# A change to a kernel

A Trainium2 kernel in raw Bass. Each change is traced through the code before it is run; then its result is given, and at the end why.

## The inputs

From the reference program:

~~~python
D_MODEL = 1024
BATCH = 1
SEQ = 1024
DEPTH = 1
DEC_BATCH = 8
DEC_SEQ = 16
PAST_LEN = 128
CHUNK = 64
W_A = 512
CONV_A_WIDTH = 3
N_HEADS = 4
HEAD_K = 128
HEAD_V = 128
W_QK = N_HEADS * HEAD_K
W_VV = N_HEADS * HEAD_V
W_QKV = 2 * W_QK + W_VV
CONV_QKV_WIDTH = 4
D_FF = 4 * D_MODEL
IN_SIZES = (W_A, W_A, W_A, W_QKV, W_VV, N_HEADS, N_HEADS, D_MODEL, D_MODEL)
IN_WIDTH = 3 * W_A + W_QKV + W_VV + 2 * N_HEADS + 2 * D_MODEL
EPS = 1e-6
kernel_name = "hybrid_stream_gconv_gdn_step"
_drawn_inputs = setup_inputs
def setup_inputs(seed: int = 0) -> dict:
    key = jax.random.key(seed)
    ks = jax.random.split(key, 24)
    f32 = jnp.float32
    nrm = lambda k, s, sc: jax.random.normal(k, s, f32) * sc
    dt = jnp.exp(jax.random.uniform(ks[10], (DEPTH, N_HEADS), f32, np.log(1e-3), np.log(1e-1)))
    return {
        "x_prompt": nrm(ks[0], (BATCH, SEQ, D_MODEL), 1.0),
        "x_sample": nrm(ks[1], (DEC_BATCH, DEC_SEQ, D_MODEL), 1.0),
        "state_conv_a": nrm(ks[2], (DEPTH, DEC_BATCH, CONV_A_WIDTH - 1, W_A), 1.0),
        "state_conv_qkv": nrm(ks[3], (DEPTH, DEC_BATCH, CONV_QKV_WIDTH - 1, W_QKV), 1.0),
        "state_delta": nrm(ks[4], (DEPTH, DEC_BATCH, N_HEADS, HEAD_K, HEAD_V), HEAD_K ** -0.5),
        "norm1_g": 1.0 + nrm(ks[5], (DEPTH, D_MODEL), 0.02),
        "w_in": nrm(ks[6], (DEPTH, D_MODEL, IN_WIDTH), D_MODEL ** -0.5),
        "conv_a_w": nrm(ks[7], (DEPTH, CONV_A_WIDTH, W_A), CONV_A_WIDTH ** -0.5),
        "w_a_out": nrm(ks[8], (DEPTH, W_A, D_MODEL), W_A ** -0.5),
        "conv_qkv_w": nrm(ks[9], (DEPTH, CONV_QKV_WIDTH, W_QKV), CONV_QKV_WIDTH ** -0.5),
        "a_log": jnp.log(jax.random.uniform(ks[11], (DEPTH, N_HEADS), f32, 1.0, 16.0)),
        "dt_bias": dt + jnp.log(-jnp.expm1(-dt)),
        "onorm_g": 1.0 + nrm(ks[12], (DEPTH, HEAD_V), 0.02),
        "w_b_out": nrm(ks[13], (DEPTH, W_VV, D_MODEL), W_VV ** -0.5),
        "w_o": nrm(ks[14], (DEPTH, D_MODEL, D_MODEL), D_MODEL ** -0.5),
        "norm2_g": 1.0 + nrm(ks[15], (DEPTH, D_MODEL), 0.02),
        "w_up": nrm(ks[16], (DEPTH, D_MODEL, D_FF), D_MODEL ** -0.5),
        "w_down": nrm(ks[17], (DEPTH, D_FF, D_MODEL), D_FF ** -0.5),
        "final_g": 1.0 + nrm(ks[18], (D_MODEL,), 0.02),
    }
def setup_inputs(seed=0):
    import zlib
    import numpy as np
    out = dict(_drawn_inputs(seed))
    spreads = {}
    factors = {'onorm_g': 8.0, 'norm2_g': 3.423, 'final_g': 2.896}
    for name, (base, spread) in spreads.items():
        noise = np.random.default_rng([zlib.crc32(name.encode()), seed]).standard_normal(out[name].shape)
        drawn = base * np.exp(spread * noise) if base else spread * noise
        out[name] = __import__('jax').numpy.asarray(drawn.astype(out[name].dtype))
    for name, factor in factors.items():
        out[name] = (out[name] * factor).astype(out[name].dtype)
    return out
~~~

## The kernel

This version passes the check below. Parts that the changes do not touch are left out, as marked.

~~~python
from contextlib import ExitStack
import numpy as np
import concourse.bass as bass
from concourse import mybir
ACT = mybir.ActivationFunctionType
ALU = mybir.AluOpType
F32 = mybir.dt.float32
F32R = mybir.dt.float32r
P = 128
D = 1024
KD = D // P
ROWS_P, STREAMS, SLEN = 1024, 8, 16
# ... lines 13 to 15 left out
NW = ROWS // NT
WA = 512
TA = WA // P
H = 4
WQKV = 1536
# ... lines 21 to 83 left out
        ps = stack.enter_context(nc.psum_tensor("ps", [P, 8, 512], F32))
# ... lines 85 to 112 left out
class Builder:
    def __init__(self, nc, stack, ps, at, mem, con, vec, ba, stat, half, hist_q, hist_a, xn_hi, xn_lo,
                 rows, qkv, ident, ones):
        self.nc, self.stack, self.ps, self.at, self.mem = nc, stack, ps, at, mem
# ... lines 117 to 120 left out
    def sems(self, *names):
        self.n_sems += 1
        made = [self.nc.alloc_semaphore(name=f"{n}_{self.n_sems}") for n in names]
# ... lines 124 to 140 left out
    def front(self, table, norm1_g, norm2_g, conv_qkv_w, conv_a_w, onorm_g, state_conv_qkv, state_conv_a,
              x_prompt, x_sample, w_in, a_log, dt_bias):
        nc, ps, stat = self.nc, self.ps, self.stat
        L, S0 = padded(4)
        A = L - 3
# ... lines 146 to 168 left out
        squared, mean, rooted, scaled_ok, turned, n_hi, n_lo = self.sems(
# ... lines 170 to 179 left out
        self.z_out = z_out = self.sems(*(f"z_out{f}" for f in range(H)))
# ... lines 181 to 185 left out
        bank = lambda f, g: nth[f, g] % 4
# ... lines 187 to 196 left out
        with nc.Block() as block:
            @block.sync
            def _(sp):
# ... lines 200 to 235 left out
                for f in range(H):
                    sp.wait_ge(z_evac, NT * (f + 1))
                    sp.dma_start(self.z_store[f], z_sb[f % 2]).then_inc(z_out[f], 16)
            @block.scalar
            def _(act):
# ... lines 241 to 246 left out
                def rounded(r):
                    act.wait_ge(turned, r + 1)
# ... lines 249 to 346 left out
            def _(pool):
# ... lines 348 to 351 left out
                for r in range(RT):
                    pool.wait_ge(mean, r + 1)
                    nc.gpsimd.tensor_tensor(stat[:, 2, r:r + 1], stat[:, 1, r:r + 1], self.half[:, 0:1],
                                            ALU.pow).then_inc(rooted, 1)
            @block.vector
            def _(dve):
# ... lines 358 to 361 left out
                def scale(r):
                    if r == 0:
                        dve.wait_ge(gain_in, 16)
                    if r >= 2:
                        dve.wait_ge(turned, r - 1)
                    dve.wait_ge(rooted, r + 1)
# ... lines 368 to 472 left out
                for f in range(H):
                    if f + 2 < H:
                        rest(TQ + f + 2)
                    if f >= 2:
                        dve.wait_ge(z_out[f - 2], 16)
# ... lines 478 to 482 left out
            def _(pe):
                def turn(r):
# ... lines 485 to 490 left out
                    last.then_inc(turned, 1)
# ... lines 492 to 543 left out
                for tile in range(2, TZ):
# ... lines 545 to 552 left out
                    if tile == 7:
                        pe.wait_ge(gate_dve, 20)
                        mm, con = nc.tensor.matmul, self.con
# ... lines 556 to 588 left out
    def delta(self, state_delta, p_delta, s_delta, conv_prompt, conv_sample):
# ... lines 590 to 595 left out
        for n in range(2):
            b = {k: small(f"{k}{n}", H, P) for k in ("dec", "ft", "egb", "kt", "vp", "pt", "ti", "tt")}
            b["qkg"] = small(f"qkg{n}", 2, H, P)
            b["qg"], b["kg"] = b["qkg"][:, 0, :, :], b["qkg"][:, 1, :, :]
            b["ww"], b["on"] = b["ti"], b["vp"]
# ... lines 601 to 603 left out
        state, sd, junk = small("state", H, P), small("sd", H, P), small("junk", H, P)
        lanes[0]["yy"], lanes[1]["yy"] = small("yy0", H, P), small("yy1", H + 1, P // 2)
        assert t[0] <= self.mem.h + RT * D * 4 - 4864
        self.delta_lanes(self.gates, self.egls, s_all, state, sd, junk, lanes, state_delta, p_delta, s_delta,
                         conv_prompt, conv_sample)
    def delta_lanes(self, v, egls, s_all, state, sd, junk, lanes, state_delta, p_delta, s_delta,
                    conv_prompt, conv_sample):
        nc, ps, con, qkv = self.nc, self.ps, self.con, self.qkv
        SAMPLE = RT - 1
        gain = self.vec[:, V_ON:V_ON + 1]
        signals = ("ngc", "sg", "gb", "kk", "pq", "ktr", "vtr", "dif", "dec", "egb", "kks", "fm", "ft", "pt", "kt", "vp",
                   "kg", "qg", "x", "yy", "t0", "tr", "tt", "tt6", "p", "ti", "fin", "tl", "ks", "rr", "u", "ww", "o", "s",
                   "sq", "osq", "f", "on", "otr", "oout", "ksq", "kn", "sigma", "k4", "vr", "qtr", "qsq", "qn")
        sem = [dict(zip(signals, self.sems(*(f"{s}{n}_done" for s in signals)))) for n in range(2)]
        tails_turned, tails_out, tails_stored, yy_cleared = self.sems("tails_turned", "tails_out", "tails_stored", "yy_cleared")
        M_TAIL = 3 * (1 + STREAMS)
        tails = self.at("state_rows", [M_TAIL, WQKV], F32, self.mem.t + 2 * 10 * 2048)
        state_done, sd_done, s_in, sv_made, sv_kept, wx_done, s_halves, s_decayed, s_out, stored = self.sems(
            "state_done", "sd_done", "s_in", "sv_made", "sv_kept", "wx_done", "s_halves", "s_decayed", "s_out", "stored")
        SV_BANKS, CHANGE_BANKS = (2, 7), (4, 6, 0, 2)
        HP, TOP = P // 2, LEVELS - 1
        bank = lambda n: ps[:, n, :].rearrange("p (h c) -> p h c", c=P)
# ... lines 626 to 629 left out
        part = lambda which, n: qkv[:, which * H:(which + 1) * H, n * P:(n + 1) * P]
# ... lines 631 to 633 left out
        per_row = lambda name, n: v[name][:, n, :, None].to_broadcast([P, H, P])
        table = lambda col, n: con[:, None, col + kind(n) * P:col + (kind(n) + 1) * P].to_broadcast([P, H, P])
        whole = lambda l: con[:, None, C_LEV + (l > 0) * P:C_LEV + ((l > 0) + 1) * P].to_broadcast([P, H, P])
        level = lambda l: con[:, None, C_HALF + (l - 1) * HP:C_HALF + l * HP].to_broadcast([P, H, HP])
# ... lines 638 to 643 stand in the diff
            @block.sync
            def _(sp):
                sp.wait_ge(tails_out, 1)
                sp.dma_start(conv_prompt.rearrange("l b t c -> (l b t) c"), tails[0:3, :]).then_inc(tails_stored, 16)
                sp.dma_start(conv_sample.rearrange("l s t c -> (l s t) c"), tails[3:M_TAIL, :]).then_inc(tails_stored, 16)
# ... lines 649 to 651 left out
                sp.wait_ge(state_done, RT - 1)
                sp.dma_start(p_delta[0, 0].rearrange("h k v -> k h v"), state[:, :, :]).then_inc(stored, 16)
# ... lines 654 to 656 left out
                sp.wait_ge(stored, 16 * (H + 1))
                for f in range(H):
                    sp.wait_ge(self.z_out[f], 16)
# ... lines 660 to 684 stand in the diff
                        mul(s_all[:, h, :, :], s_all[:, h, :, :], egls[:, :, h:h + 1].to_broadcast([P, STREAMS, P])
                            ).then_inc(s_decayed, 1)
                def rooted(n):
                    b, s, c, _ = of(n)
# ... lines 689 to 709 stand in the diff
                copy = nc.scalar.copy
                def exps(n):
                    b, s, c, z = of(n)
                    act.wait_ge(s["dif"], c + 1)
                    nc.scalar.activation(b["dec"][:, :, :], b["dec"][:, :, :], ACT.Exp).then_inc(s["dec"], 1)
                def grown(n):
                    b, s, c, z = of(n)
                    if c:
                        act.wait_ge(s["kg"], c)
                        act.wait_ge(s["qg"], c)
                    nc.scalar.activation(b["egb"][:, :, :], bank(z + 2), ACT.Exp).then_inc(s["egb"], 1)
                def turned(n):
                    b, s, c, z = of(n)
                    act.wait_ge(s["tr"], c + 1)
                    copy(b["tt"][:, :, :], bank(z + 2)).then_inc(s["tt6"], 1)
                def taken(n, l):
                    b, s, c, z = of(n)
                    if l < last_level(n):
                        act.wait_ge(s["p"], 5 * c + l)
                        copy(even(b["ti"], l), blocks(bank(z + 1)[:, :, 0:HP], l)).then_inc(s["ti"], 1)
# ... lines 730 to 736 stand in the diff
                    for h in range(H):
                        nc.scalar.activation(junk[:, h, :], bank(z + 1)[:, h, :], ACT.Square,
                                             accum_out=v["osum"][:, n, h:h + 1]).then_inc(s["sq"], 1)
                def key_squares(n):
                    b, s, c, z = of(n)
# ... lines 742 to 761 stand in the diff
                def keys(n):
                    b, s, c, z = of(n)
                    if c:
# ... lines 765 to 774 left out
                def back(n):
                    b, s, c, z = of(n)
                    act.wait_ge(s["otr"], c + 1)
                    nc.scalar.activation(part(0, n), bank(z + 3), ACT.Copy, scale=gain).then_inc(s["oout"], 1)
                def stream_products(x):
                    act.wait_ge(sv_made, x + 1)
                    copy(qkv[:, 2 * H:2 * H + 2, 2 * x * P:2 * (x + 1) * P],
                         ps[:, SV_BANKS[x], :].rearrange("p (w c) -> p w c", w=2)).then_inc(sv_kept, 1)
                key_squares(0)
# ... lines 784 to 820 stand in the diff
                back(SAMPLE - 1)
                back(SAMPLE)
            @block.vector
            def _(dve):
                tensor = nc.vector.tensor_tensor
                def differences(n):
                    b, s, c, z = of(n)
                    dve.wait_ge(s["ngc"], c + 1)
                    dve.wait_ge(s["gb"], c + 1)
                    tensor(b["dec"][:, :, :], bank(z + 2), b["dec"][:, :, :], ALU.add).then_inc(s["dif"], 1)
                def scaled_keys(n):
                    b, s, c, z = of(n)
                    dve.wait_ge(s["sg"], c + 1)
                    dve.wait_ge(s["kk"], c + 1)
                    tensor(b["ft"][:, :, :], bank(z), b["ft"][:, :, :], ALU.mult).then_inc(s["kks"], 1)
                def decayed(n):
                    b, s, c, z = of(n)
                    dve.wait_ge(s["dec"], c + 1)
                    dve.wait_ge(s["kks"], c + 1)
                    tensor(b["ft"][:, :, :], b["ft"][:, :, :], b["dec"][:, :, :], ALU.mult).then_inc(s["fm"], 1)
                def factors(n):
                    b, s, c, z = of(n)
                    dve.wait_ge(s["fm"], c + 1)
                    tensor(b["ft"][:, :, :], idb, b["ft"][:, :, :], ALU.subtract).then_inc(s["ft"], 1)
                def queries(n):
                    b, s, c, z = of(n)
                    dve.wait_ge(s["pq"], c + 1)
                    tensor(b["pt"][:, :, :], bank(z + 1), b["dec"][:, :, :], ALU.mult).then_inc(s["pt"], 1)
                def key_norms(n):
                    b, s, c, z = of(n)
                    dve.wait_ge(s["ksq"], H * (c + 1))
# ... lines 852 to 859 left out
                def values(n):
                    b, s, c, z = of(n)
                    dve.wait_ge(s["vr"], c + 1)
                    dve.wait_ge(s["vtr"], c + 1)
                    tensor(b["vp"][:, :, :], bank(z + 3), per_row("vr", n), ALU.mult).then_inc(s["vp"], 1)
# ... lines 865 to 870 stand in the diff
                def turned(n, l):
                    b, s, c, z = of(n)
                    if l <= last_level(n):
                        dve.wait_ge(s["ti"], 5 * c + l - 1)
                        nc.vector.transpose(flat(b["tt"]), flat(b["ti"])).then_inc(s["tt"], 1)
                def masked(n, l):
                    b, s, c, z = of(n)
                    if l <= last_level(n):
                        dve.wait_ge(s["x"], TOP * c + l)
                        if n == SAMPLE and l == last_level(n):
                            tensor(b["yy"][:, :, :], bank(z), whole(l), ALU.mult).then_inc(s["yy"], 1)
                        else:
                            tensor(blocks(packed(b["yy"]), l), even(bank(z), l), blocks(level(l), l), ALU.mult).then_inc(s["yy"], 1)
                def solved(n):
                    b, s, c, z = of(n)
                    dve.wait_ge(s["fin"], c + 1)
                    if n == SAMPLE:
                        nc.vector.tensor_copy(b["tt"][:, :, :], bank(z + 1)).then_inc(s["tl"], 1)
                    else:
                        nc.vector.tensor_copy(b["tt"][0:HP, :, HP:P], bank(z + 1)[0:HP, :, HP:P]).then_inc(s["tl"], 1)
                def rest(n):
                    b, s, c, z = of(n)
                    dve.wait_ge(s["ks"], (n + 1) // 2 if n % 2 else n // 2)
# ... lines 894 to 896 left out
                def weighted(n):
                    b, s, c, z = of(n)
                    dve.wait_ge(s["u"], c + 1)
                    tensor(b["ww"][:, :, :], bank(z), per_row("sigma", n), ALU.mult).then_inc(s["ww"], 1)
                def carry(n):
                    b, s, c, z = of(n)
                    dve.wait_ge(s["s"], c + 1)
                    if n:
                        dve.wait_ge(sd_done, n)
                        tensor(state[:, :, :], bank(z + 2), sd[:, :, :], ALU.add).then_inc(state_done, 1)
                    else:
                        nc.vector.tensor_copy(state[:, :, :], bank(z + 2)).then_inc(state_done, 1)
                def mean(n):
                    b, s, c, z = of(n)
                    dve.wait_ge(s["qsq"], H * (c + 1))
                    nc.vector.tensor_scalar(v["q_eps"][:, n, :], v["qsum"][:, n, :], 4 * EPS, P * EPS, ALU.add, ALU.mult
                                            ).then_inc(s["qn"], 1)
                    dve.wait_ge(s["sq"], H * (c + 1))
# ... lines 915 to 917 left out
                def spread(h):
                    ww = lanes[SAMPLE % 2]["ww"]
                    tensor(qkv[:, H + h, 0:STREAMS * P].rearrange("p (s c) -> p s c", c=P),
                           ww[:, h, None, :].to_broadcast([P, STREAMS, P]),
                           con[:, C_SEQ:C_SEL, None].to_broadcast([P, STREAMS, P]), ALU.mult).then_inc(wx_done, 1)
# ... lines 923 to 927 left out
                        tensor(s_all[:, h, 4 * x:4 * x + 4, :], s_all[:, h, 4 * x:4 * x + 4, :], bank(CHANGE_BANKS[j % 4]),
                               ALU.add).then_inc(s_out, 1)
# ... lines 930 to 982 stand in the diff
                mean(SAMPLE - 1)
                dve.wait_ge(sem[SAMPLE % 2]["ww"], SAMPLE // 2 + 1)
                dve.wait_ge(sem[1]["kg"], SAMPLE // 2)
                spread(0)
                spread(1)
                mean(SAMPLE)
                spread(2)
                spread(3)
# ... lines 991 to 993 left out
            def _(pe):
                mm, turn = nc.tensor.matmul, nc.tensor.transpose
                def spread(n):
                    b, s, c, z = of(n)
                    if n >= 2:
                        pe.wait_ge(state_done, n - 1)
                    for h in range(H):
                        last = turn(bank(z + 2)[:, h, :], v["gc"][:, n, h:h + 1].to_broadcast([P, P]), self.ident)
                    last.then_inc(s["gb"], 1)
                def key_products(n):
                    b, s, c, z = of(n)
                    for h in range(H):
                        last = mm(bank(z)[:, h, :], part(1, n)[:, h, :], part(1, n)[:, h, :], start=True, stop=True)
                    last.then_inc(s["kk"], 1)
                def query_products(n):
                    b, s, c, z = of(n)
                    if c:
                        pe.wait_ge(s["on"], H * c)
                    for h in range(H):
                        last = mm(bank(z + 1)[:, h, :], part(1, n)[:, h, :], part(0, n)[:, h, :], start=True, stop=True)
                    last.then_inc(s["pq"], 1)
                def turn_keys(n):
                    b, s, c, z = of(n)
                    if n == 2:
                        pe.wait_ge(s["qsq"], H)
                    elif c:
                        pe.wait_ge(s["rr"], c if n % 2 else c - 1)
                    for h in range(H):
                        last = turn(bank(z + 3)[:, h, :], part(1, n)[:, h, :], self.ident)
                    last.then_inc(s["ktr"], 1)
                def turn_values(n):
                    b, s, c, z = of(n)
                    if c:
                        pe.wait_ge(s["oout"], c)
                    else:
                        pe.wait_ge(s["ksq"], H)
                        pe.wait_ge(s["kt"], H)
                    for h in range(H):
                        last = turn(bank(z + 3)[:, h, :], part(2, n)[:, h, :], self.ident)
                    last.then_inc(s["vtr"], 1)
                def turn_queries(n):
                    b, s, c, z = of(n)
                    pe.wait_ge(s["vp"], c + 1)
                    for h in range(H):
                        last = turn(bank(z + 3)[:, h, :], part(0, n)[:, h, :], self.ident)
                    last.then_inc(s["qtr"], 1)
                def level_begin(n, l):
                    b, s, c, z = of(n)
                    if l > last_level(n):
                        return
                    if l == 1:
# ... lines 1045 to 1057 stand in the diff
                        return
                    if l == 1:
                        pe.wait_ge(s["pt"], c + 1)
                    if l == TOP:
                        pe.wait_ge(s["tt6"], c + 1)
                    else:
                        pe.wait_ge(s["tt"], 5 * c + l)
                    pe.wait_ge(s["yy"], 6 * c + l)
                    if l < last_level(n):
                        if l == 1 and c == 0:
                            pe.wait_ge(yy_cleared, 2)
                        for h in range(H):
                            last = mm(bank(z + 1)[:, h, :], b["tt"][:, h, :], flat(b["yy"])[:, h * HP:h * HP + P],
                                      start=True, stop=True)
                        last.then_inc(s["p"], 1)
                    elif n == SAMPLE:
                        for h in range(H):
                            last = mm(bank(z + 1)[:, h, :], b["yy"][:, h, :], b["tt"][:, h, :], start=True, stop=True)
                        last.then_inc(s["fin"], 1)
                    else:
                        for h in range(H):
                            last = mm(bank(z + 1)[:, h, :], flat(b["yy"])[:, h * HP:h * HP + P], b["tt"][:, h, :],
                                      start=True, stop=True)
                        last.then_inc(s["fin"], 1)
                def state_rows(n):
                    b, s, c, z = of(n)
                    pe.wait_ge(s["kg"], c + 1)
                    pe.wait_ge(s["qsq"], H * (c + 1))
                    pe.wait_ge(state_done, n)
                    for h in range(H):
                        last = mm(bank(z + 3)[:, h, :], b["kg"][:, h, :], state[:, h, :], start=True, stop=True)
                    last.then_inc(s["ks"], 1)
                def stream_products(x):
                    b, s, c, z = of(SAMPLE)
                    if x == 0:
                        pe.wait_ge(s["kg"], c + 1)
                        pe.wait_ge(s["qg"], c + 1)
                        pe.wait_ge(s_in, 16 * H)
                    else:
                        pe.wait_ge(sem[1]["rr"], SAMPLE // 2)
                    out = ps[:, SV_BANKS[x], :].rearrange("p (w h c) -> p w h c", w=2, h=2)
                    for h in range(2):
                        for r in range(STREAMS):
                            rows = slice(r * SLEN, (r + 1) * SLEN)
                            last = mm(out[:, :, h, rows], s_all[:, 2 * x + h, r, :], b["qkg"][:, :, 2 * x + h, rows],
                                      start=True, stop=True)
                    last.then_inc(sv_made, 1)
                def stream_key_rows():
# ... lines 1106 to 1109 left out
                    last.then_inc(s["ks"], 1)
                def stream_query_rows():
                    b, s, c, z = of(SAMPLE)
                    for h in range(H):
                        mm(bank(z + 1)[:, h, :], sv(0, h), self.ident, start=(h == 0), stop=False)
                def solve(n):
                    b, s, c, z = of(n)
                    pe.wait_ge(s["tl"], c + 1)
                    if n:
                        pe.wait_ge(s["rr"], (n + 1) // 2 if n % 2 else n // 2)
                    for h in range(H):
                        last = mm(bank(z)[:, h, :], b["tt"][:, h, :], b["vp"][:, h, :], start=True, stop=True)
                    last.then_inc(s["u"], 1)
                def state_part(n):
# ... lines 1124 to 1126 left out
                    pe.wait_ge(s["qg"], c + 1)
                    for h in range(H):
                        mm(bank(z + 1)[:, h, :], b["qg"][:, h, :], state[:, h, :], start=(h == 0), stop=False)
                def output(n):
                    b, s, c, z = of(n)
                    pe.wait_ge(s["ww"], c + 1)
                    for h in range(H):
                        last = mm(bank(z + 1)[:, h, :], b["pt"][:, h, :], b["ww"][:, h, :], start=(n == 0),
                                  stop=(n == 0 or h == H - 1))
                    last.then_inc(s["o"], 1)
                def new_state(n):
                    b, s, c, z = of(n)
                    pe.wait_ge(s["kt"], H * (c + 1))
                    for h in range(H):
                        last = mm(bank(z + 2)[:, h, :], b["kt"][:, h, :], b["ww"][:, h, :], start=True, stop=True)
                    last.then_inc(s["s"], 1)
                def new_streams(h):
                    b, s, c, z = of(SAMPLE)
                    pe.wait_ge(wx_done, h + 1)
                    if h == 0:
                        pe.wait_ge(state_done, SAMPLE)
                        pe.wait_ge(s["kt"], H * (c + 1))
                    for x in range(2):
# ... lines 1150 to 1152 left out
                        mm(ps[:, CHANGE_BANKS[j % 4], :], b["kt"][:, h, :], qkv[:, H + h, x * 512:(x + 1) * 512],
                           start=True, stop=True).then_inc(s_halves, 1)
                def turn_output(n):
                    b, s, c, z = of(n)
                    pe.wait_ge(s["on"], H * (c + 1))
                    if valid(n + 2):
                        pe.wait_ge(s["ksq"], H * (c + 2))
                        pe.wait_ge(s["kt"], H * (c + 2))
                    for h in range(H):
                        last = turn(bank(z + 3)[:, h, :], b["on"][:, h, :], self.ident)
                    last.then_inc(s["otr"], 1)
# ... lines 1164 to 1225 stand in the diff
                output(SAMPLE)
                new_streams(0)
                turn_output(SAMPLE - 1)
# ... lines 1229 to 1232 left out
    def middle(self, w_in, w_b_out, w_a_out, a_prompt, a_sample):
        nc, ps = self.nc, self.ps
        L, S0 = padded(3)
        A = L - 2
# ... lines 1237 to 1253 left out
        for col, first in ((COL_GB, True), (0, None), (COL_GA, False)):
            if first is None:
                UNITS += [(kind, f) for f in range(TA) for kind in ("C", "X", "B")]
            else:
                for i in range(KD // 2):
                    UNITS += [("gb" if first else "ga", 2 * i), ("gb" if first else "ga", 2 * i + 1),
                              ("yb" if first else "ya", i)]
# ... lines 1261 to 1263 left out
        for u, (kind, m) in enumerate(UNITS):
            tiles = (2 * m, 2 * m + 1) if kind in ("yb", "ya") else (m,)
            THIRDS += [(u, tile, g) for tile in tiles for g in range(NT)]
            if (kind, m) == ("ga", 0):
                THIRDS.append((u, "tails", 0))
        nth = {x: n for n, x in enumerate(THIRDS)}
        last_third = {u: n for n, (u, tile, _) in enumerate(THIRDS) if tile != "tails"}
        by_act = lambda n: UNITS[THIRDS[n][0]][0] in ("gb", "ga", "C") and THIRDS[n][1] != "tails"
# ... lines 1272 to 1279 left out
        done_at = [sum(tile != "tails" for _, tile, _ in THIRDS[:n + 1]) for n in range(len(THIRDS))]
        unit_of = {x: n for n, x in enumerate(UNITS)}
        bank = lambda u, tile, g: nth[u, tile, g] % 8
# ... lines 1283 to 1287 left out
        cleared, hist, conv, a_hi, a_lo, summed, tails_turned, tails_stored = self.sems(
# ... lines 1289 to 1300 left out
        with nc.Block() as block:
            @block.sync
            def _(sp):
# ... lines 1304 to 1320 left out
                for u in range(2, NU):
                    load(u)
                    if u == unit_of["ya", 0] + 1:
                        sp.wait_ge(dve_evac, evac[nth[unit_of["ga", 0], "tails", 0]])
# ... lines 1325 to 1328 left out
            def _(act):
# ... lines 1330 to 1374 left out
            def _(dve):
# ... lines 1376 to 1442 left out
                for u in range(NU):
# ... lines 1444 to 1456 left out
                    if u == unit_of["ga", 0]:
                        dve.wait_ge(a_lo, TA)
                        dve.wait_ge(tails_turned, 1)
                        nc.vector.tensor_copy(back[:, :], ps[0:18, nth[u, "tails", 0] % 8, :]).then_inc(dve_evac, 1)
            @block.tensor
            def _(pe):
                for n, (u, tile, g) in enumerate(THIRDS):
# ... lines 1464 to 1466 left out
                    if tile == "tails":
# ... lines 1468 to 1470 left out
                        last.then_inc(tails_turned, 1)
# ... lines 1472 to 1480 left out
                    ks = 4 if y else KD
# ... lines 1482 to 1487 left out
    def close(self, w_o, x_prompt, x_sample, norm2_g, w_up, w_down, final_g, y_prompt, y_sample):
        nc, ps, stat = self.nc, self.ps, self.stat
# ... lines 1490 to 1509 left out
        gain_in, mix_hi, mix_lo, wo_done, added, squared, mean, rooted, scaled_ok = self.sems(
            "gain_in", "mix_hi", "mix_lo", "wo_done", "added", "squared", "mean", "rooted", "scaled_ok")
        wo_freed, turned, n_hi, n_lo = self.sems("wo_freed", "turned", "n_hi", "n_lo")
# ... lines 1513 to 1526 left out
        with nc.Block() as block:
            @block.sync
            def _(sp):
# ... lines 1530 to 1569 left out
            def _(act):
# ... lines 1571 to 1587 left out
                def rounded(r):
                    act.wait_ge(turned, r + 1)
# ... lines 1590 to 1647 left out
            def _(pool):
                for r in range(RT):
                    pool.wait_ge(mean, r + 1)
                    nc.gpsimd.tensor_tensor(stat[:, 2, r:r + 1], stat[:, 1, r:r + 1], self.half[:, 0:1],
                                            ALU.pow).then_inc(rooted, 1)
# ... lines 1653 to 1657 left out
            def _(dve):
# ... lines 1659 to 1667 left out
                def add_x(r):
# ... lines 1669 to 1672 left out
                    for half in range(2):
                        part = rows[:, r, half * 512:(half + 1) * 512]
                        dve.wait_ge(wo_done, 2 * r + half + 1)
                        nc.vector.tensor_tensor(part, ps[:, 2 * (r % 2) + half, :], part, ALU.add).then_inc(added, 1)
# ... lines 1677 to 1680 left out
                def scale(r):
                    if r == 0:
                        dve.wait_ge(gain_in, 16)
                    else:
                        dve.wait_ge(turned, r)
                    dve.wait_ge(rooted, r + 1)
# ... lines 1687 to 1694 left out
                def hidden_third(c, g):
                    part = relu_t[:, g * NW:(g + 1) * NW]
                    dve.wait_ge(relu_done, 6 * c + 4 + g)
                    nc.vector.tensor_tensor(part, part, part, ALU.mult).then_inc(relu_sq, 1)
# ... lines 1699 to 1710 left out
                def add(c, n, r, half):
                    part = rows[:, r, half * 512:(half + 1) * 512]
                    dve.wait_ge(down_done, 2 * RT * c + (n + 1))
                    nc.vector.tensor_tensor(part, ps[:, 6 + n % 2, :], part, ALU.add).then_inc(summed, 1)
# ... lines 1715 to 1776 left out
            def _(pe):
# ... lines 1778 to 1785 left out
                def turn(r):
# ... lines 1787 to 1792 left out
                    last.then_inc(turned, 1)
# ... lines 1794 to 1907 left out
~~~

## The check

Each version is built for the chip and then run in the instruction-level simulator with its race detector on. The run must end, and the outputs must be finite and agree with the reference within bounds. A version can fail by a data race, a semaphore race, a deadlock, NaN or inf, wrong values, a read of memory that it has not written, or a refusal by the build. The simulator fills memory that was never written with NaN and refuses most reads of bytes that still belong to an earlier tile.

## Change 1, to the kernel above

~~~diff
--- before.py
+++ after.py
@@ -638,6 +638,7 @@
         sv = lambda which, h: qkv[:, 2 * H + which, h * P:(h + 1) * P]
         valid = lambda n: 0 <= n <= SAMPLE
         PERIODS = range(RT)
+        rows_read = lambda n: n // 2 - 1 if n % 2 == 0 else n // 2
         def of(n):
             return lanes[n % 2], sem[n % 2], n // 2, 4 * (n % 2)
         with nc.Block() as block:
@@ -660,25 +661,38 @@
             @block.gpsimd
             def _(pool):
                 mul = lambda out, x, y: nc.gpsimd.tensor_tensor(out, x, y, ALU.mult)
-                def tables(n):
+                def differences(n):
                     b, s, c, _ = of(n)
                     if c:
                         pool.wait_ge(s["pt"], c)
                     nc.gpsimd.tensor_tensor(b["dec"][:, :, :], table(C_NEG, n), per_row("gc", n), ALU.subtract
                                             ).then_inc(s["ngc"], 1)
+                def strict(n):
+                    b, s, c, _ = of(n)
                     if c:
                         pool.wait_ge(s["x"], TOP * c)
                     pool.wait_ge(s["sigma"], c + 1)
                     mul(b["ft"][:, :, :], table(C_STR, n), per_row("sigma", n)).then_inc(s["sg"], 1)
+                def value_scale(n):
+                    b, s, c, _ = of(n)
                     pool.wait_ge(s["k4"], c + 1)
                     nc.gpsimd.tensor_tensor(v["vr"][:, n, :], v["k4"][:, n, :], self.half[:, 44:44 + H], ALU.pow
                                             ).then_inc(s["vr"], 1)
-                def decayed(n):
+                def decayed_queries(n):
                     b, s, c, _ = of(n)
                     pool.wait_ge(s["egb"], c + 1)
-                    pool.wait_ge(s["ft"], c + 1)
+                    if c:
+                        pool.wait_ge(s["o"], c)
+                    mul(b["qg"], part(0, n), b["egb"][:, :, :]).then_inc(s["qg"], 1)
+                def decayed_keys(n):
+                    b, s, c, _ = of(n)
+                    pool.wait_ge(s["tt"], 5 * c + 1)
+                    if rows_read(n) > 0:
+                        pool.wait_ge(s["ks"], rows_read(n))
                     mul(b["kg"], part(1, n), b["egb"][:, :, :]).then_inc(s["kg"], 1)
-                    mul(b["qg"], part(0, n), b["egb"][:, :, :]).then_inc(s["qg"], 1)
+                def state_decay(n):
+                    pool.wait_ge(state_done, n)
+                    mul(sd[:, :, :], state[:, :, :], per_row("egl", n)).then_inc(sd_done, 1)
                 def stream_decays():
                     for h in range(H):
                         pool.wait_ge(sv_made, h // 2 + 1)
@@ -689,21 +703,26 @@
                     pool.wait_ge(s["osq"], c + 1)
                     nc.gpsimd.tensor_tensor(v["f"][:, n, :], v["osq"][:, n, :], self.half[:, 0:H], ALU.pow
                                             ).then_inc(s["f"], 1)
-                tables(0)
                 for b in lanes:
                     nc.gpsimd.memset(flat(b["yy"])[:, H * HP:H * HP + HP], 0.0).then_inc(yy_cleared, 1)
+                differences(0)
+                differences(1)
+                strict(0)
                 for period in PERIODS:
-                    B, A = period, period - 1
-                    if valid(A) and 0 < A < SAMPLE:
-                        pool.wait_ge(state_done, A)
-                        mul(sd[:, :, :], state[:, :, :], per_row("egl", A)).then_inc(sd_done, 1)
-                    decayed(B)
+                    B, old = period, period - 2
+                    if valid(old):
+                        rooted(old)
+                    value_scale(B)
+                    decayed_queries(B)
+                    decayed_keys(B)
                     if valid(B + 1):
-                        tables(B + 1)
-                    else:
-                        stream_decays()
-                    if valid(A):
-                        rooted(A)
+                        strict(B + 1)
+                    if 0 < B < SAMPLE:
+                        state_decay(B)
+                    if valid(B + 2):
+                        differences(B + 2)
+                stream_decays()
+                rooted(SAMPLE - 1)
                 rooted(SAMPLE)
             @block.scalar
             def _(act):
@@ -730,7 +749,9 @@
                 def squares(n):
                     b, s, c, z = of(n)
                     act.wait_ge(s["o"], c + 1)
-                    if n < SAMPLE:
+                    if n + 2 <= SAMPLE:
+                        act.wait_ge(s["ksq"], H * (c + 2))
+                    elif n < SAMPLE:
                         act.wait_ge(sem[(n + 1) % 2]["qsq"], H * ((n + 1) // 2 + 1))
                     else:
                         act.wait_ge(sem[(n - 1) % 2]["sq"], H * ((n - 1) // 2 + 1))
@@ -742,20 +763,20 @@
                     act.wait_ge(s["ktr"], c + 1)
                     if n == 1:
                         act.wait_ge(sem[0]["ksq"], H)
-                    elif n == 2:
-                        act.wait_ge(sem[0]["qsq"], H)
-                    elif n > 2:
-                        act.wait_ge(sem[(n - 3) % 2]["sq"], H * ((n - 3) // 2 + 1))
+                    elif n > 1:
+                        act.wait_ge(s["qsq"], H * c)
                     for h in range(H):
                         nc.scalar.activation(junk[:, h, :], bank(z + 3)[:, h, :], ACT.Square,
                                              accum_out=v["ksum"][:, n, h:h + 1]).then_inc(s["ksq"], 1)
                 def query_squares(n):
                     b, s, c, z = of(n)
                     act.wait_ge(s["qtr"], c + 1)
-                    if n < SAMPLE:
-                        act.wait_ge(sem[(n + 1) % 2]["ksq"], H * ((n + 1) // 2 + 1))
+                    if n == 0:
+                        act.wait_ge(sem[1]["ksq"], H)
+                    elif n < SAMPLE:
+                        act.wait_ge(sem[(n - 1) % 2]["sq"], H * ((n - 1) // 2 + 1))
                     else:
-                        act.wait_ge(sem[(n - 2) % 2]["sq"], H * ((n - 2) // 2 + 1))
+                        act.wait_ge(sem[(n - 1) % 2]["qsq"], H * ((n - 1) // 2 + 1))
                     for h in range(H):
                         nc.scalar.activation(junk[:, h, :], bank(z + 3)[:, h, :], ACT.Square,
                                              accum_out=v["qsum"][:, n, h:h + 1]).then_inc(s["qsq"], 1)
@@ -784,37 +805,34 @@
                 keys(0)
                 for period in PERIODS:
                     B, A, old = period, period - 1, period - 2
-                    prompt = valid(A) and A < SAMPLE
-                    if valid(B):
-                        exps(B)
-                    if prompt:
+                    if valid(old):
+                        squares(old)
+                    if valid(A):
+                        query_squares(A)
+                    exps(B)
+                    if valid(A):
                         taken(A, 4)
-                    if valid(old) and old < SAMPLE:
+                    if valid(old):
                         normed(old)
-                    if valid(B):
-                        grown(B)
-                    if prompt:
+                    if valid(A):
                         taken(A, 5)
                     if valid(old):
                         back(old)
-                    if prompt:
+                    grown(B)
+                    if valid(A):
                         turned(A)
-                    if valid(B):
-                        taken(B, 1)
+                    taken(B, 1)
                     if valid(B + 1):
                         key_squares(B + 1)
-                    if valid(B):
-                        taken(B, 2)
-                        if B == SAMPLE:
-                            stream_products(0)
-                        query_squares(B)
-                        if B == SAMPLE:
-                            stream_products(1)
-                        taken(B, 3)
-                    if valid(A):
-                        squares(A)
+                    taken(B, 2)
                     if valid(B + 1):
                         keys(B + 1)
+                    else:
+                        stream_products(0)
+                        query_squares(B)
+                        stream_products(1)
+                    taken(B, 3)
+                squares(SAMPLE - 1)
                 squares(SAMPLE)
                 normed(SAMPLE - 1)
                 normed(SAMPLE)
@@ -865,6 +883,8 @@
                 def first(n):
                     b, s, c, z = of(n)
                     dve.wait_ge(s["ft"], c + 1)
+                    if c:
+                        dve.wait_ge(s["o"], c)
                     tensor(b["tt"][:, :, :], b["ft"][:, :, :], whole(0), ALU.mult).then_inc(s["tt"], 1)
                     dve.wait_ge(s["tt"], 5 * c + 1)
                     nc.vector.transpose(flat(b["ti"]), flat(b["tt"])).then_inc(s["t0"], 1)
@@ -930,53 +950,44 @@
                 key_norms(0)
                 for period in PERIODS:
                     B, A, old = period, period - 1, period - 2
-                    prompt = valid(A) and A < SAMPLE
-                    if valid(B):
-                        differences(B)
-                    if prompt:
+                    differences(B)
+                    if valid(A):
                         masked(A, 4)
-                    if valid(old) and old < SAMPLE:
+                    if valid(old):
                         mean(old)
-                    if valid(B):
-                        scaled_keys(B)
-                        decayed(B)
-                    if prompt:
+                    scaled_keys(B)
+                    decayed(B)
+                    factors(B)
+                    if valid(A):
                         turned(A, 5)
-                    if valid(B):
-                        factors(B)
-                    if prompt:
                         masked(A, 5)
-                    if valid(B):
-                        first(B)
-                        queries(B)
-                    if prompt and A:
+                    first(B)
+                    queries(B)
+                    if A > 0:
                         rest(A)
-                    if valid(B):
-                        masked(B, 1)
-                    if prompt:
+                    masked(B, 1)
+                    if valid(A):
                         masked(A, 6)
+                    values(B)
+                    if B == 0:
+                        dve.wait_ge(self.z_out[2], 16)
+                        dve.wait_ge(self.z_out[3], 16)
+                        dve.wait_ge(tails_turned, 1)
+                        nc.vector.tensor_copy(tails[:, :].rearrange("p (b c) -> p b c", c=512),
+                                              ps[0:M_TAIL, 4:7, :]).then_inc(tails_out, 1)
+                    if valid(A):
                         solved(A)
-                    if valid(B):
-                        turned(B, 2)
-                        masked(B, 2)
+                    turned(B, 2)
+                    masked(B, 2)
+                    if valid(A):
+                        weighted(A)
+                    turned(B, 3)
                     if valid(B + 1):
                         key_norms(B + 1)
-                    if valid(B):
-                        values(B)
-                        if B == 0:
-                            dve.wait_ge(self.z_out[2], 16)
-                            dve.wait_ge(self.z_out[3], 16)
-                            dve.wait_ge(tails_turned, 1)
-                            nc.vector.tensor_copy(tails[:, :].rearrange("p (b c) -> p b c", c=512),
-                                                  ps[0:M_TAIL, 4:7, :]).then_inc(tails_out, 1)
-                    if prompt:
-                        weighted(A)
-                    if valid(B):
-                        turned(B, 3)
-                        masked(B, 3)
-                        turned(B, 4)
-                    if prompt:
+                    masked(B, 3)
+                    if valid(A):
                         carry(A)
+                    turned(B, 4)
                 rest(SAMPLE)
                 solved(SAMPLE)
                 weighted(SAMPLE)
@@ -1045,13 +1056,14 @@
                         pe.wait_ge(s["t0"], c + 1)
                     else:
                         pe.wait_ge(s["ti"], 5 * c + l - 1)
-                    for h in range(H):
-                        last = mm(bank(z)[:, h, :], b["ft"][:, h, :], b["ti"][:, h, :], start=True, stop=True)
-                    last.then_inc(s["x"], 1)
                     if l == TOP:
+                        pe.wait_ge(s["egb"], c + 1)
                         for h in range(H):
                             last = turn(bank(z + 2)[:, h, :], b["ti"][:, h, :], self.ident)
                         last.then_inc(s["tr"], 1)
+                    for h in range(H):
+                        last = mm(bank(z)[:, h, :], b["ft"][:, h, :], b["ti"][:, h, :], start=True, stop=True)
+                    last.then_inc(s["x"], 1)
                 def level_end(n, l):
                     b, s, c, z = of(n)
                     if l > last_level(n):
@@ -1164,62 +1176,52 @@
                 turn_keys(0)
                 for period in PERIODS:
                     B, A, old = period, period - 1, period - 2
-                    prompt = valid(A) and A < SAMPLE
                     if B == 1:
                         pe.wait_ge(tails_out, 1)
-                    if valid(B):
-                        spread(B)
-                    if prompt:
+                    spread(B)
+                    if valid(A):
                         level_begin(A, 4)
-                    if valid(B):
-                        key_products(B)
-                    if prompt:
+                    key_products(B)
+                    if valid(A):
                         level_end(A, 4)
                         if A:
                             state_rows(A)
                         level_begin(A, 5)
-                    if valid(B):
-                        query_products(B)
+                    query_products(B)
                     if B == 0:
                         for f in range(TQ):
                             last = turn(ps[0:M_TAIL, 4 + f // 4, f % 4 * P:(f % 4 + 1) * P], self.tail[:, f, :], self.ident)
                         last.then_inc(tails_turned, 1)
-                    if prompt:
+                    if valid(A):
                         level_end(A, 5)
                     if valid(old):
                         turn_output(old)
-                    if valid(B):
-                        level_begin(B, 1)
-                    if prompt:
+                    level_begin(B, 1)
+                    if valid(A):
                         level_begin(A, 6)
-                    if valid(B):
-                        level_end(B, 1)
+                    level_end(B, 1)
+                    turn_values(B)
+                    if valid(A):
+                        level_end(A, 6)
+                    level_begin(B, 2)
                     if valid(B + 1):
                         turn_keys(B + 1)
-                    if prompt:
-                        level_end(A, 6)
-                    if valid(B):
-                        level_begin(B, 2)
-                        turn_values(B)
+                    else:
+                        stream_products(0)
+                    if valid(A):
+                        solve(A)
+                    level_end(B, 2)
+                    turn_queries(B)
                     if B == SAMPLE:
-                        stream_products(0)
-                    if prompt:
-                        solve(A)
-                    if valid(B):
-                        level_end(B, 2)
-                    if prompt:
+                        stream_products(1)
+                    if valid(A):
                         state_part(A)
-                    if valid(B):
-                        turn_queries(B)
-                        if B == SAMPLE:
-                            stream_products(1)
-                        level_begin(B, 3)
-                    if prompt:
+                    level_begin(B, 3)
+                    if valid(A):
+                        new_state(A)
+                    level_end(B, 3)
+                    if valid(A):
                         output(A)
-                    if valid(B):
-                        level_end(B, 3)
-                    if prompt:
-                        new_state(A)
                 stream_key_rows()
                 solve(SAMPLE)
                 stream_query_rows()
~~~

### Trace

1. The hunks in order.
- Hunk 1: adds `rows_read`.
- Hunk 2 (pool): splits `tables` into `differences`, `strict` and `value_scale`, and `decayed` into `decayed_queries` and `decayed_keys`. Adds `state_decay`. Buffers dec, ft, vr, qg, kg, sd; semaphores ngc, sg, vr, qg, kg, sd_done.
- Hunk 3 (pool): new loop order, with `differences` two tiles ahead.
- Hunks 4 and 5 (act): other waits in `squares`, `key_squares`, `query_squares` (junk; sq, ksq, qsq).
- Hunk 6 (act): new order, with `squares` and `query_squares` moved to the next period.
- Hunk 7 (vector): `first` also waits on `o`.
- Hunk 8 (vector): new order; `values`, `weighted`, `carry` move.
- Hunk 9 (PE): at `TOP`, the `tr` transposes go before the `x` products and wait on `egb`.
- Hunk 10 (PE): new order; `turn_values`, `state_part`, `new_state`, `output` move, and `new_state(A)` now precedes `output(A)`.

2. Sizes. ROWS_P is 1024 and the streams add 8*16 = 128 rows, so there are 9 row tiles and SAMPLE is 8. `PERIODS` gives B = 0..8, so A never exceeds 7 and dropping `A < SAMPLE` changes nothing inside the loop. `old` runs to 6; `squares(SAMPLE - 1)` and pool `rooted(SAMPLE - 1)` follow the loop. Each tile is still covered once.

3. kg reuse. Is `rows_read` right? `state_rows` runs for n = 1..7 only. For n = 2 the lane-0 count needed is 0. For n = 3 it is 1 (tile 1), for n = 4 it is 1 (tile 2), for n = 8 it is 3 (tiles 2, 4, 6). The counts match. qg reuse is held by `pool.wait_ge(s["o"], c)`, since `output(n-2)` follows `state_part(n-2)` on the PE and matmuls complete in program order.

4. dec and ft reuse. `differences(B + 2)` waits for `pt` c, given by `queries(B)`, the last reader of dec for tile B. `strict(B + 1)` waits for x at TOP*c, the last ft product of tile B-1. With `x` still incremented after the level-6 products, that closes. The `tr` transposes write `bank(z + 2)`, whose reader `grown` is covered by the new `egb` wait.

5. sd. `state_decay(1)` waits `state_done` 1, from `carry(0)`; `carry(1)` waits `sd_done` 1. `state_decay(2)` waits `state_done` 2, incremented by `carry(1)`, which has read sd. Middle and last (n = 7, `state_done` 7) follow the same pattern.

6. pt and tt reuse. `first(n)` waits `o` at c before it writes tt, and `queries(n)` follows it on vector, so pt is free after `output(n-2)`; `solve(n-2)` is earlier on the PE. This closes.

7. junk order on act. The chain is key_squares(B+1), squares(B-1), query_squares(B), key_squares(B+2). `squares(old)` waits `ksq` H*(c+2), `query_squares(A)` waits `sq` of A-1, and `key_squares(B+1)` waits `qsq` H*c, which tile A supplies. Tile 0 waits `ksq` of lane 1 and `key_squares(2)` waits `qsq` H. Tile 8's query squares wait `qsq` of tile 7, and `squares(7)`, with n + 2 = 9, waits `qsq` of tile 8. It closes.

8. Bank z+3. `turn_keys(2)` in period 1 waits `qsq` H, which act gives at the start of period 1. `turn_keys(3)` waits lane-1 `rr` 1 from `rest(1)`, earlier on vector in period 2. `turn_values(n)` waits `oout` c, after `turn_output(n-2)`, which itself waits ksq and kt of tile n. Is vp overwritten while it still holds `on`? `values(n)` waits `vtr`, behind `turn_output(n-2)`. No.

9. Is there a cycle in period 1 (B = 1, A = 0)? PE `level_begin(1,1)` needs `t0` from `first(1)`, behind `masked(0,5)`, whose x was issued earlier. `level_end(0,6)` needs `tt6`, act's `turned(0)`, behind `grown(1)`; `grown(1)` follows `exps(1)`, fed by `differences(1)`. `turn_values(1)` needs ksq and kt from period 0. `values(1)` needs `vr`, behind nothing late on pool. `solve(0)` needs `tl`, from `solved(0)` after `fin`. `level_end(1,2)` needs `turned(1,2)` and `masked(1,2)`, both ahead of `weighted(0)`. `turn_queries(1)` needs vp from `values(1)`. `level_begin(1,3)` needs ti 2 from `taken(1,2)`. All are reachable, so period 1 gets as far as `new_state(0)`. The wait inside `keys` is left out; its act position is after `taken(B,2)`, so the PE can reach `new_state(A)` whatever it asks of that product.

10. `new_state`. Its body is `pe.wait_ge(s["kt"], H * (c + 1))`, then `mm(bank(z + 2)[:, h, :], b["kt"][:, h, :], b["ww"][:, h, :], ...)`. The ww operand is written by vector's `weighted`: `tensor(b["ww"][:, :, :], bank(z), per_row("sigma", n), ALU.mult).then_inc(s["ww"], 1)`, after `dve.wait_ge(s["u"], c + 1)`. The wait on `s["ww"]` sits only in `output(n)`. Before the change `output(A)` ran first on the PE and covered both. Now the order is `new_state(A)`, `level_end(B, 3)`, `output(A)`. Does anything else order `weighted(A)` before the read?

11. Candidates in period 1 between `solve(0)` (which gives `u`) and `new_state(0)`:
- `level_end(1,2)` waits lane-1 tt 2 and yy 2. Vector runs `turned(1,2)`, `masked(1,2)`, then `weighted(0)`, so both come before the write.
- `turn_queries(1)` waits vp 1 from `values(1)`, earlier still.
- `state_part`: three lines are left out, one presumably the usual unpacking; the printed wait is `qg`, a pool product of `decayed_queries`, which does not depend on `weighted`.
- `level_begin(1,3)` waits ti 2 from act's `taken(1,2)`, which waits p 2 from `level_end(1,2)`. Act before it runs `key_squares(2)` on `ktr` and `qsq`, nothing from `weighted`.
- `kt` H for tile 0 was reached before period 0.
The first PE wait that implies `weighted(0)` is `pe.wait_ge(s["tt"], 5 * c + l)` in `level_end(1, 3)`, since `turned(1,3)` follows `weighted(0)`. It comes after the read.

12. What would the read find? `b["ww"]` is `b["ti"]`, so the bytes are the level-5 inverse of tile 0 or a half-overwritten ww. The bytes are written, so neither NaN nor an unwritten read follows. The architecture page of the Trainium skill says engines run in parallel and are ordered only by semaphores. The write by vector and the read by the PE of the same SBUF are therefore unordered, in each of periods 1 to 8. On a late `weighted` the state would be wrong too, but the unordered pair exists on any timing.

13. Remaining places. `new_state(A)` overwrites `bank(z + 2)` after `tt6` was waited in `level_end(A,6)`, so that bank is clean. `output(A)` overwrites or accumulates in `bank(z + 1)` after `tl`. In the last period `stream_products(0)` writes bank 2 after kg and qg of tile 8, which imply egb was read; `stream_products(1)` writes bank 7 after lane-1 `rr` 4, given by tiles 1, 3, 5, 7. No second fault appears there.

14. Weighing. The reorder took `new_state` out from behind the only `ww` wait. No deadlock or refusal stands before period 1. The forecast is a data race on `b["ww"]` between `weighted(0)` and `new_state(0)`, reported before values are compared. The one reservation is the three unseen lines of `state_part`.

Verdict before the run: it fails with a data race (chance of passing: 4 in 100).

### Result

The version failed with a data race.

~~~text
RaceCondition: Single-core race (core 0)
READ(ti0_72_2291) without proper synchronization with prior op WRITE(ti0_72_2291) which is DVE instruction #242, but this READ is only synchronized with DVE instructions through #241.
Prior Instruction I-2991 : DVE TensorTensor wait:S[u0_done_10]>=1 out=[dt.float32@ti0_72_2291_set:[[512, 128], [1, 512]]] in=[dt.float32@ps_set:[[4096, 128], [1, 512]], dt.float32@sigma_52_100_set:[[36, 128], [1, 4], [0, 128]]] op=AluOpType.mult  update:S[ww0_done_10]++1
Current Instruction I-3664 :  PE Matmult wait:S[kt0_done_10]>=4 out=[dt.float32@ps_set+1024:[[4096, 128], [1, 128]]] in=[dt.float32@ti0_72_2291_set:[[512, 128], [1, 128]], dt.float32@kt0_69_2288_set:[[512, 128], [1, 128]]] start_tensor_calc=True stop_tensor_calc=True tile_size=(128, 128) tile_position=(0, 0) 
~~~

## Trying a fix

Steps 10 to 12 found this. In the message, WRITE #242 is `weighted(0)`, updating `ww0_done_10`; the current PE `Matmult`, waiting on `kt0_done_10` >= 4, is `new_state(0)`, which reads `ti0_72_2291`, the `b["ww"]` alias. A repair needs the `ww` wait before that first reader.

~~~diff
--- before.py
+++ after.py
@@ -1149,4 +1149,5 @@
                 def new_state(n):
                     b, s, c, z = of(n)
+                    pe.wait_ge(s["ww"], c + 1)
                     pe.wait_ge(s["kt"], H * (c + 1))
                     for h in range(H):
~~~

Each tile increments `ww` once per lane, so c + 1 names this tile's write, and `new_state(A)` stays ahead of `output(A)`. The new wait closes no printed cycle: `weighted(A)` needs `u` from `solve(A)`, earlier on the PE, and the vector work before it needs the scalar engine only through `taken(B, 1)`. The left-out wait in `keys` likely asks for `s`, and `taken(B, 2)` precedes it. A second race behind the first one is the main risk. Chance of passing: 86 in 100.

The patched version passed the check.

The pass confirms that the wait ends the race without a deadlock; the patched version was not run on a chip. It cures the fault, puts `new_state(A)` behind the write that it raced with, and keeps the new order. The forecast says the vector engine needs the scalar engine "only through `taken(B, 1)`"; `decayed(B)` also needs `exps(B)`, and `fin` needs `tt6`. Its remark on `keys` guessed at a left-out line.

## Why change 1 failed

On its own engine a wait guards only what is issued after it, so the first reader of an operand that another engine writes needs that wait, or another wait that implies the write, ahead of it. The rule comes from the code; the architecture page of the Trainium skill adds that only semaphores order engines. Before the change, `output(A)` came first, and its `ww` wait covered `new_state(A)` too. A chip is exposed as well: a late `weighted` leaves old or half-written bytes as the moving operand and gives a wrong state.

The trace in hindsight. The forecast of the trace was right, and by the real cause. Steps 10 and 11 decided it: the PE's only printed `ww` wait had moved behind the read, and the first PE wait that implies `weighted(0)` is `tt` at 3 in `level_end(1, 3)`.

Steps 10 and 14 call the wait in `output(n)` the only one on `ww`, which holds for the PE alone: vector also waits on tile 8's `ww` after its loop, which orders nothing on the PE here. Step 11 rested partly on the three left-out lines of `state_part`; the result settles that they do not order tile 0's write. Its claim that `kt` of tile 0 is reached before the loop rested on the unprinted body of `keys`; the printed `kt` wait in `turn_values(0)`, on the PE in period 0, is enough to show that `kt` holds nothing back in period 1.

The trace named no second fault, and the pass of the patched version, with one added wait, agrees with its closed steps on deadlock, junk and banks.

To carry over. When two consumers of one operand on the same engine are swapped, check which of them carried the wait on its producer, and whether any wait before the new first consumer still implies that write.
